# A change to a kernel

A Trainium2 kernel in raw Bass. Each change is traced through the code before it is run; then its result is given, and at the end why.

## The inputs

From the reference program:

~~~python
D_MODEL = 2048
BATCH = 1
SEQ = 256
DEPTH = 1
N_DIFF_HEADS = 8
DIFF_QK_DIM = 64
DIFF_V_DIM = 2 * DIFF_QK_DIM
N_DSA_HEADS = 8
DSA_HEAD_DIM = 128
N_IDX_HEADS = 16
IDX_DIM = 64
INDEX_TOPK = 256
D_FF = ((8 * D_MODEL // 3 + 255) // 256) * 256
ROPE_THETA = 500000.0
ROPE_FRACTION = 4
Q_BLOCK = 128
ADA_CHUNKS = 6
RMS_EPS = 1e-6
DIFF_Q = N_DIFF_HEADS * 2 * DIFF_QK_DIM
DIFF_K = N_DIFF_HEADS * 2 * DIFF_QK_DIM
DIFF_V = N_DIFF_HEADS * DIFF_V_DIM
DSA_Q = N_DSA_HEADS * DSA_HEAD_DIM
DSA_K = DSA_HEAD_DIM
DSA_V = DSA_HEAD_DIM
IDX_Q = N_IDX_HEADS * IDX_DIM
IDX_K = IDX_DIM
IDX_W = N_IDX_HEADS
PROJ_SIZES = (DIFF_Q, DIFF_K, DIFF_V, DSA_Q, DSA_K, DSA_V, IDX_Q, IDX_K, IDX_W)
PROJ_TOTAL = sum(PROJ_SIZES)
MIX_WIDTH = DIFF_V + N_DSA_HEADS * DSA_HEAD_DIM
N_HEADS = 16
QK_NOPE_DIM = 128
ROPE_DIM = 64
V_HEAD_DIM = 128
Q_LORA_RANK = 512
KV_LORA_RANK = 512
MLA_WIDTH = N_HEADS * V_HEAD_DIM
CONV_WIDTH = D_MODEL
CONV_K = 3
ROPE_THETA_2 = 10000.0
BLOCK_Q = 128
def setup_inputs(seed=0):
    out = dict(first_inputs(seed))
    for name, value in second_inputs(seed + 1).items():
        if name != "x":
            out[name + "_2"] = value
    return out
def setup_inputs(seed=0):
    import zlib
    import numpy as np
    out = dict(_drawn_inputs(seed))
    spreads = {}
    factors = {'lambda_q1': 8.0, 'q_a_norm_g_2': 8.0, 'kv_a_norm_g_2': 8.0, 'post_norm_g_2': 4.022}
    for name, (base, spread) in spreads.items():
        noise = np.random.default_rng([zlib.crc32(name.encode()), seed]).standard_normal(out[name].shape)
        drawn = base * np.exp(spread * noise) if base else spread * noise
        out[name] = __import__('jax').numpy.asarray(drawn.astype(out[name].dtype))
    for name, factor in factors.items():
        out[name] = (out[name] * factor).astype(out[name].dtype)
    return out
~~~

## The kernel

This version passes the check below. Parts that the changes do not touch are left out, as marked.

~~~python
from contextlib import ExitStack
import numpy as np
import concourse.bass as bass
from concourse import mybir
P = 128
D = 2048
KD = D // P
S = 256
FF = 5632
EPS = 1e-6
NEG = -1e30
MARK = -3e38
# ... lines 13 to 19 left out
W_IN = 5456
C_DQ, C_DK, C_DV, C_SQ, C_SK, C_SV, C_IQ, C_IK, C_IW = 0, 1024, 2048, 3072, 4096, 4224, 4352, 5376, 5440
W_IN2 = 15424
B_QA, B_KV, B_KR, B_Z, B_CIN, B_BG, B_CG, B_ZC, B_GM, B_GC = (
# ... lines 24 to 26 left out
NRAW = 4
# ... lines 28 to 43 left out
    def op(self, fn, *tokens):
        self.wait(*tokens)
        self.n += 1
        fn(self.eng).then_inc(self.sem, 1)
        return self.sem, self.n
class DmaQueue(Queue):
    def __init__(self, eng):
        self.eng, self.passed, self.count = eng, {}, {}
    def load(self, sem, fn, *tokens):
        self.wait(*tokens)
# ... lines 54 to 60 stand in the diff
        self.Ex = sb("Ex_" + name, [P, 768])
        self.ET = sb("ET_" + name, [P, 768])
        self.sm = sb("sm_" + name, [P, 4, 4])
        self.rt = sb("rt_" + name, [P, 4, nrope])
        self.q_free = self.ex_free = self.et_free = self.sm_free = self.rt_free = None
def chunk_plan():
    plan = []
    def lin(w, k0, c0, n):
        plan.append(("lin", w, k0, c0, n))
    def win_cols(cg):
# ... lines 71 to 78 stand in the diff
    rest = [("ada", g, j) for g in range(8, 20) for j in range(4)]
    for cg in W_IN_ORDER:
        for q in range(4):
            lin("w_in", 4 * q, *win_cols(cg))
# ... lines 83 to 98 stand in the diff
    assert not rest
    rest = [("ada", g, j) for g in range(20, 24) for j in range(4)]
    for third in ((0, 4), (4, 8), (8, 11)):
        for cg in range(*third):
            for w in ("w_gate", "w_up"):
                for q in range(4):
                    lin(w, 4 * q, 512 * cg, 512)
                    if rest:
                        plan.append(rest.pop(0))
# ... lines 108 to 114 stand in the diff
        for j in range(2):
            if j == 0:
                for q in range(4):
                    lin("w_in_2", 4 * q, B_Z + 512 * i, 512)
            lin("w_q_b_2", 0, 384 * (2 * i + j), 384)
            lin("w_kv_b_2", 0, 512 * (2 * i + j), 512)
            if j == 0:
                for q in range(4):
                    lin("w_in_2", 4 * q, B_GM + 512 * i, 512)
    for i in range(4):
        for q in range(4):
            lin("w_o_mla_2", 4 * q, 512 * i, 512)
    for i in range(4):
        for b in (B_CIN, B_CG, B_BG, B_ZC):
            for q in range(4):
                lin("w_in_2", 4 * q, b + 512 * i, 512)
    for i in range(4):
        for q in range(4):
            lin("w_in_2", 4 * q, B_GC + 512 * i, 512)
# ... lines 134 to 139 left out
def build(nc, A, out, debug=None):
    ctx = ExitStack()
    with ctx:
        scope = [ctx]
        def sb(name, shape, dt=F32):
            return scope[-1].enter_context(nc.sbuf_tensor(name, shape, dt))
# ... lines 146 to 152 left out
            (nc.tensor, "s_pe"), (nc.scalar, "s_act"), (nc.vector, "s_dve"), (nc.gpsimd, "s_pool")))
        sp = DmaQueue(nc.sync)
        s_raw = [sem(f"s_raw{i}") for i in range(NRAW)]
        s_const, s_rows, s_b24, s_pos, s_lam, s_g, s_spill, s_back, s_out = (
            sem(n) for n in ("s_const", "s_rows", "s_b24", "s_pos", "s_lam", "s_g", "s_spill", "s_back", "s_out"))
        s_g2, s_g3, s_brows = sem("s_g2"), sem("s_g3"), sem("s_brows")
        s_x = [sem("s_x0"), sem("s_x1")]
        s_end = [sem(f"s_end{i}") for i in range(4)]
        raw = sb("raw", [P, NRAW, 4, 512])
        whi = sb("whi", [P, NHL, 2, 512], F32R)
        wlo = sb("wlo", [P, NHL, 2, 512], F32R)
        Ahi = sb("Ahi", [P, KD, S], F32R)
        Alo = sb("Alo", [P, KD, S], F32R)
# ... lines 166 to 168 left out
        ident, cmask, ones, invf = const[:, 0:128], const[:, 128:256], const[:, 256:384], const[:, 384:440]
# ... lines 170 to 172 left out
        cs = sb("cs", [P, 16])
# ... lines 174 to 178 left out
        modT = sb("modT", [P, 96])
# ... lines 180 to 183 left out
        bank = [ctx.enter_context(nc.psum_tensor(f"bank{i}", [P, 512], F32)) for i in range(8)]
        lin_bank = [(bank[0], bank[1]), (bank[2], bank[3])]
        lin_free = [[], []]
        misc = [(bank[i], None) for i in range(4, 8)]
        lanes = [[], []]
        def acquire():
            while not misc:
                tick()
            return misc.pop(0)
        def have(n):
            while len(misc) < n:
                yield
        def release(b, *tokens):
            misc.append((b, list(tokens)))
        def tick():
            for jobs in lanes:
                if jobs:
                    try:
                        next(jobs[0])
                    except StopIteration:
                        jobs.pop(0)
        def finish_side():
            while any(lanes):
                tick()
        plan = chunk_plan()
# ... lines 209 to 221 stand in the diff
        cs_tok = [None]
# ... lines 223 to 229 stand in the diff
            else:
                _, w, k0, c0, n = item
                m = A[w][0] if len(A[w].shape) == 3 else A[w]
                src = m.rearrange("(k p) n -> p k n", p=P)[:, k0:k0 + 4, c0:c0 + n]
            dst = raw[:, c % NRAW, :, 0:n]
            chunk_tok[c] = sp.load(s_raw[c % NRAW], lambda e: e.dma_start(dst, src), *free)
        def ada_step(c):
            _, g, j = plan[c]
            if j == 0:
                ada_set[g] = len(ada_order) % 2
                ada_order.append(g)
                if len(ada_order) > 2:
                    ada_take(ada_order[-3])
            s = ada_set[g]
            for jj in range(4):
                k = 4 * j + jj
                w = raw[:, c % NRAW, jj, :]
                a = acc[0][:, s, jj % 2, :]
                col = cs[:, k:k + 1]
                if k < 2:
                    t = dve.op(lambda e, a=a, w=w, col=col: e.tensor_scalar(a, w, col, None, ALU.mult),
                               chunk_tok[c], cs_tok[0], ada_free[s])
                else:
                    t = dve.op(lambda e, a=a, w=w, col=col: e.scalar_tensor_tensor(
                        out=a, in0=w, scalar=col, in1=a, op0=ALU.mult, op1=ALU.add),
                        chunk_tok[c], ada_half[g, jj % 2])
                ada_half[g, jj % 2] = t
            if j == 3:
# ... lines 258 to 263 stand in the diff
            i = st["lin"]
            st["lin"] += 1
            r = raw[:, c % NRAW, 2 * h:2 * h + 2, 0:n]
            hi, lo = whi[:, i % NHL, :, 0:n], wlo[:, i % NHL, :, 0:n]
            free = used[i - NHL] if i >= NHL else None
            t = act.op(lambda e: e.activation(hi, r, ACT.Copy), chunk_tok[c], free)
            q = pool if pool_lo[0] and i % pool_lo[0] == 1 else dve
            t2 = q.op(lambda e: e.tensor_tensor(lo, r, hi.bitcast(F32), ALU.subtract), t, free)
            split[u] = (i, t, t2)
            return [t2]
        half_tok = {}
        def process_units(upto):
# ... lines 276 to 284 stand in the diff
            tok = None
            for h in range(2):
                c, hh = u = lin_units[st["use"]]
                assert plan[c] == ("lin", w, k0, c0, n) and hh == h, (plan[c], w, k0, c0, n)
                ahead = lin_units[min(st["use"] + AHEAD, len(lin_units) - 1)]
                process_units(unit_at[ahead])
                i, t_hi, t_lo = split[u]
                def mm(e, i=i, h=h):
                    for kk in range(2):
                        k = k0 + 2 * h + kk - kbase
                        for tb in range(2):
                            o = lin_bank[s][tb][:, 0:n]
                            xs = slice(tb * P, tb * P + P)
                            a_hi, a_lo = hi_a[:, k, xs], lo_a[:, k, xs]
                            w_hi, w_lo = whi[:, i % NHL, kk, 0:n], wlo[:, i % NHL, kk, 0:n]
                            beg, end = first and h == 0 and kk == 0, last and h == 1 and kk == 1
                            e.matmul(o, a_hi, w_hi, start=beg, stop=False)
                            e.matmul(o, a_hi, w_lo, start=False, stop=False)
                            ins = e.matmul(o, a_lo, w_hi, start=False, stop=end)
                    return ins
                tok = pe.op(mm, t_hi, t_lo, ready, lin_free[s] if first and h == 0 else None)
                used[i] = tok
                st["use"] += 1
                for _ in range(ticks):
                    tick()
            return tok
# ... lines 311 to 314 left out
        def group(w, c0, n, act_hl, ready, ks=(0, 4, 8, 12), kbase=0, ticks=1):
            s = next_set()
            for j, k0 in enumerate(ks):
                r = ready[(k0 - kbase) // 4] if isinstance(ready, list) else ready
# ... lines 319 to 326 stand in the diff
        bT = sb("bT", [P, 96])
        phase()
        rows = sb("rows", [P, P])
        brows = sb("brows", [96, P])
# ... lines 331 to 337 left out
        ldot = sb("ldot", [P, 2])
        lexp = sb("lexp", [P, 2])
# ... lines 340 to 345 stand in the diff
            t_rows = sp.load(s_rows, lambda e, r0=r0, n=n, src=src: e.dma_start(
# ... lines 347 to 359 stand in the diff
        t_id = dve.op(lambda e: e.tensor_copy(identb[:, :], ident), t_const)
        t_mask = dve.op(lambda e: e.tensor_copy(cmaskb[:, :], cmask), t_const)
        t_eps = dve.op(lambda e: e.memset(eps[:, :], EPS))
        b, f = acquire()
        t = pe.op(lambda e: e.transpose(b[:, 0:NROW], rows[0:NROW, :], ident[0:NROW, 0:NROW]), t_rows, t_const, f)
        t_cols = dve.op(lambda e: e.tensor_copy(cols[:, :], b[:, 0:NROW]), t)
        release(b, t_cols)
        b, f = acquire()
        t = pe.op(lambda e: e.transpose(b[:, 0:96], brows[:, :], ident[0:96, 0:96]), t_brows, t_const, f)
        t_bT = dve.op(lambda e: e.tensor_copy(bT[:, :], b[:, 0:96]), t)
        release(b, t_bT)
        t = act.op(lambda e: e.activation(sig[:, :], cols[:, R_C:R_C + 16], ACT.Sigmoid), t_cols)
        cs_tok[0] = dve.op(lambda e: e.tensor_tensor(cs[:, :], cols[:, R_C:R_C + 16], sig[:, :], ALU.mult), t)
# ... lines 373 to 381 left out
        for tb in range(2):
# ... lines 383 to 409 left out
        def row_rstd(src, n, tb, junk, *tokens):
            t = act.op(lambda e: e.activation(junk, src, ACT.Square, accum_out=ssq[:, tb, 0:1]), rs_free[tb], *tokens)
            t = act.op(lambda e: e.activation(ssq[:, tb, 1:2], ssq[:, tb, 0:1], ACT.Sqrt, bias=eps[:, :],
                                              scale=1.0 / n), t, t_eps)
            return dve.op(lambda e: e.reciprocal(rstd[:, tb:tb + 1], ssq[:, tb, 1:2]), t)
# ... lines 415 to 420 left out
        def turn_block(src, ksrc, tokens):
            b, f = acquire()
            def tr(e):
                for kk in range(2):
                    for tb in range(2):
                        ins = e.transpose(b[:, kk * S + tb * P:kk * S + tb * P + P], src(ksrc + kk, tb), ident)
                return ins
# ... lines 428 to 476 left out
        def ada_cols(g):
            b, f = acquire()
            s = ada_set[g]
            def tr(e):
                for fb in range(4):
                    fs = slice(fb * P, fb * P + P)
                    ins = e.transpose(b[:, fs], acc[0][:, s, 0, fs], ident)
                return ins
            t = pe.op(tr, ada_tok[g], f)
            ada_free[s] = [t]
            o = modT[:, 4 * g:4 * g + 4]
            t = dve.op(lambda e: e.tensor_reduce(o, b[:, :].rearrange("p (f k) -> p f k", k=P), AX_X, ALU.add), t)
            release(b, t)
            return dve.op(lambda e: e.tensor_tensor(o, o, bT[:, 4 * g:4 * g + 4], ALU.add), t, t_bT)
        def ada_rows(g, n, *tokens):
            b, f = acquire()
            s = ada_set[g]
            def mm(e):
                e.matmul(b[:, :], ones, acc[0][:, s, 0, :], start=True, stop=False)
                return e.matmul(b[:, :], ident[0:24, g:g + 1].to_broadcast([24, P]), b24[:, :], start=False, stop=True)
            t = pe.op(mm, ada_tok[g], t_b24, f)
            ada_free[s] = [t]
            gq = G[:, 512 * n:512 * n + 512]
            t = dve.op(lambda e: e.tensor_tensor(gq, gq, b[:, :], ALU.mult), t, *tokens)
# ... lines 501 to 507 stand in the diff
            if 8 <= g < 12 or g >= 20:
                mod_tok[g] = ada_rows(g, g % 4, t_g)
# ... lines 510 to 519 stand in the diff
        A_tok = [None] * 4
        first_sets = (0, 1)
# ... lines 522 to 530 stand in the diff
                in1=cols[:, R_G1 + 4 * q:R_G1 + 4 * q + 4], op0=ALU.add, op1=ALU.mult), *tm)
            A_tok[q] = operand_shifted((Ahi, Alo), tmpA, 4 * q, lambda k, tb: xn[:, tb, k * P:k * P + P],
                               lambda k: gs[:, k:k + 1], lambda k: modT[:, k:k + 1], t, *xn_tok)
            for s, cg in ((0, 8), (1, 9)):
                first[s] = lin_chunk("w_in", 4 * q, cg * 512, 512, (Ahi, Alo), A_tok[q], s, q == 0, q == 3)
# ... lines 536 to 538 left out
        P1 = sb("P1", [P, 2, W_IN])
# ... lines 540 to 547 left out
        skT = sb("skT", [P, S])
        rl = sb("rl", [P, 768])
        sqj = sb("sqj", [P, P])
        lane = [Lane(sb, "a", 256), Lane(sb, "b", 256)]
        P_tok = {}
        alt = [0]
        def evac_P1(cg, s, t):
            c0, n = cg * 512, min(512, W_IN - cg * 512)
# ... lines 556 to 561 left out
        def rope(buf, tb, c0, h, d, half, tcol, ln, *tokens):
            v = buf[:, tb, c0:c0 + h * d].rearrange("p (h d) -> p h d", d=d)
            x1, x2 = v[:, :, 0:half], v[:, :, half:2 * half]
            c = cos[:, tb, tcol:tcol + half].unsqueeze(1).broadcast_to([P, h, half])
            s = sin[:, tb, tcol:tcol + half].unsqueeze(1).broadcast_to([P, h, half])
            r = [ln.rt[:, i, 0:h * half].rearrange("p (h d) -> p h d", d=half) for i in range(4)]
            for o, a, b in ((r[0], x1, c), (r[1], x2, s), (r[2], x2, c), (r[3], x1, s)):
                t = dve.op(lambda e, o=o, a=a, b=b: e.tensor_tensor(o, a, b, ALU.mult), t_trig, ln.rt_free, *tokens)
            dve.op(lambda e: e.tensor_tensor(x1, r[0], r[1], ALU.subtract), t)
            ln.rt_free = dve.op(lambda e: e.tensor_tensor(x2, r[2], r[3], ALU.add), t)
            return ln.rt_free
        def turn_pair(dst, src, tokens, free):
            b, f = acquire()
            def tr(e):
                for tb in range(2):
                    ins = e.transpose(b[:, tb * P:tb * P + P], src(tb), ident)
                return ins
            t = pe.op(tr, f, t_const, *tokens)
            t = act.op(lambda e: e.activation(dst, b[:, 0:S], ACT.Copy), t, free)
            release(b, t)
            return t
        def attend(ln, maps, scale, masks, ready, done):
# ... lines 584 to 586 left out
            def sc(e):
                for tb in (1, 0):
# ... lines 589 to 592 left out
                    k0, mk = masks(tb)
                    for m in range(2):
                        ins = e.matmul(bk[m][0][:, part[tb]][:, k0:P * (tb + 1)], identb[:, :], mk,
# ... lines 596 to 615 left out
        def weigh(ln, nm, values, done, *tokens):
            yield from have(nm)
            bt = [acquire() for _ in range(nm)]
            def tr(e):
                for m in range(nm):
                    x0 = 384 * m
                    e.transpose(bt[m][0][:, 0:128], ln.Ex[:, x0 + 256:x0 + 384], ident)
                    e.transpose(bt[m][0][:, 128:256], ln.Ex[:, x0:x0 + 128], ident)
                    ins = e.transpose(bt[m][0][:, 256:384], ln.Ex[:, x0 + 128:x0 + 256], ident)
                return ins
            t = pe.op(tr, *[f for _, f in bt], *tokens)
            ln.ex_free = t
            toks = []
            for m in range(nm):
                o, i = ln.ET[:, m * 384:m * 384 + 384], bt[m][0][:, 0:384]
                if m == 0:
                    toks.append(act.op(lambda e, o=o, i=i: e.activation(o, i, ACT.Copy), t, ln.et_free))
                else:
# ... lines 634 to 639 stand in the diff
                for m in range(nm):
                    e.matmul(b[:, m * P:m * P + P], ln.ET[:, m * 384:m * 384 + 128], values(m, 0),
                             start=True, stop=True)
                    o = b[:, (nm + m) * P:(nm + m) * P + P]
                    e.matmul(o, ln.ET[:, m * 384 + 128:m * 384 + 256], values(m, 0), start=True, stop=False)
                    ins = e.matmul(o, ln.ET[:, m * 384 + 256:m * 384 + 384], values(m, 1), start=False, stop=True)
                return ins
            t = pe.op(pv, f, toks)
            ln.et_free = t
            done.append((b, t))
            yield
        def causal(tb):
            return P * tb, cmaskb[:, :]
# ... lines 653 to 665 stand in the diff
            rl_free = None
            for hp in range(8):
                q = ln.qT[:, 0, :]
                yield from have(1)
                t_q = turn_pair(q, lambda tb, hp=hp: P1[:, tb, C_IQ + 128 * hp:C_IQ + 128 * hp + 128], t, ln.q_free)
                yield
                yield from have(2)
                bk = [acquire(), acquire()]
                def lg(e):
# ... lines 675 to 677 left out
                    for m in range(2):
                        r = slice(64 * m, 64 * m + 64)
                        ins = e.matmul(bk[m][0][:, 256:384], q[r, 0:128], ikT[r, 0:128], start=True, stop=True)
                    return ins
                t1 = pe.op(lg, bk[0][1], bk[1][1], t_q, t_ik)
# ... lines 683 to 687 left out
                for m in range(2):
                    h = 2 * hp + m
                    for tb in range(2):
# ... lines 691 to 697 left out
                        else:
                            t_acc[tb] = dve.op(lambda e, o=o, i=i, col=col: e.scalar_tensor_tensor(
                                out=o, in0=i, scalar=col, in1=o, op0=ALU.mult, op1=ALU.add), t1, t_acc[tb])
# ... lines 701 to 703 left out
            for tb in range(2):
                n = P * (tb + 1)
                d = isc[:, tb, P * tb:n]
                t = dve.op(lambda e, d=d: e.tensor_tensor(d, d, cmask, ALU.add), t_acc[tb], t_const)
# ... lines 708 to 715 left out
                t = dve.op(lambda e, w=w, tb=tb: e.tensor_tensor(w[:, P * tb:P * tb + P], w[:, P * tb:P * tb + P],
                                                               cmask, ALU.add), t)
# ... lines 718 to 730 stand in the diff
                    yield from have(1)
                    t_q.append(turn_pair(ln.qT[:, m, :], lambda tb, m=m, c0=c0: P1[:, tb, c0 + 128 * m:c0 + 128 * m + 128],
                                         t, ln.q_free))
                yield
# ... lines 735 to 741 stand in the diff
                b, t1 = got[0]
                o = P1[:, :, c0:c0 + 256].rearrange("p t (m d) -> p t m d", m=2)
                i = b[:, :].rearrange("p (t m d) -> p t m d", t=2, m=2)
                r = ln.sm[:, 1, :].rearrange("p (t m) -> p t m", t=2).unsqueeze(3).broadcast_to([P, 2, 2, P])
                t1 = dve.op(lambda e: e.tensor_tensor(o, i, r, ALU.mult), t1, done[1], *t_q)
                release(b, t1)
                mix_tok["s", hp] = ln.sm_free = t1
                yield
        dk_tok = {}
        def differential(ln, heads):
            lo, hi = heads[0], heads[-1] + 1
            cg = lo // 4
            t = []
# ... lines 755 to 761 stand in the diff
                t_q = []
                for i, c in enumerate((c0, C_DK + 128 * h)):
                    yield from have(1)
                    t_q.append(turn_pair(ln.qT[:, i, :], lambda tb: P1[:, tb, c:c + 128], t, ln.q_free))
                yield
                done = []
                maps = [lambda tb, r=slice(64 * m, 64 * m + 64): [
                    (ln.qT[r, 0, tb * P:tb * P + P], ln.qT[r, 1, 0:P * tb + P])] for m in range(2)]
                yield from attend(ln, maps, 0.125, causal, t_q, done)
                ln.q_free = done[0]
                t1 = dve.op(lambda e: e.tensor_scalar(ln.sm[:, 0, 0:1], ln.sm[:, 1, 1:2], neglam, None, ALU.mult),
                            done[1], t_lamb)
                t1 = dve.op(lambda e: e.tensor_scalar(ln.sm[:, 0, 1:2], ln.sm[:, 1, 3:4], neglam, None, ALU.mult), t1)
                for tb in range(2):
                    e1, e2 = (ln.Ex[:, 0:256], ln.Ex[:, 384:640]) if tb else (ln.Ex[:, 256:384], ln.Ex[:, 640:768])
                    t2 = dve.op(lambda e, e1=e1, tb=tb: e.tensor_scalar(
                        e1, e1, ln.sm[:, 1, 2 * tb:2 * tb + 1], None, ALU.mult), t1)
# ... lines 779 to 784 stand in the diff
                b, t1 = got[0]
                o = P1[:, :, c0:c0 + 128]
                t1 = dve.op(lambda e: e.tensor_copy(o, b[:, 0:256].rearrange("p (t d) -> p t d", t=2)), t1, *t_q)
                release(b, t1)
                for tb in range(2):
                    t2 = act.op(lambda e, tb=tb, h=h: e.activation(
                        sqj[:, :], P1[:, tb, c0:c0 + 128], ACT.Square, accum_out=ss16[:, tb, h, 0:1]), t1, sq_free[0])
# ... lines 792 to 796 left out
            for tb in range(2):
                o = P1[:, tb, C_DQ + 128 * lo:C_DQ + 128 * hi].rearrange("p (h d) -> p h d", d=128)
                r = ss16[:, tb, lo:hi, 0].unsqueeze(2).broadcast_to([P, len(heads), P])
                t2 = dve.op(lambda e, o=o, r=r: e.tensor_tensor(o, o, r, ALU.mult), t1)
            mix_tok["d", lo] = t2
            yield
        pool_lo[0] = 2
        act.wait(t_trig, t_lamb, A_tok[3])
        dve.wait(t_trig, t_lamb, A_tok[3])
# ... lines 806 to 821 stand in the diff
        end_in = last_in
        mixA = [None] * 4
        def mix_operand(k0, *tokens):
            def col(k):
                return (C_DQ if k < 8 else C_SQ - 1024) + k * P
# ... lines 827 to 846 stand in the diff
                i = lin_bank[s][tb][:, :]
                o = y[:, tb, 512 * g:512 * g + 512]
                t1 = act.op(lambda e, i=i, o=o, tb=tb: e.activation(o, i, ACT.Square, accum_out=ssq[:, tb, g:g + 1]), t)
                toks.append(dve.op(lambda e, i=i, o=o: e.tensor_tensor(o, i, G[:, 512 * g:512 * g + 512], ALU.mult),
                                   t1, G_tok))
            lin_free[s] = toks
            return toks
        def post_finish(y, toks, dst, *tokens):
            t = dve.op(lambda e: e.tensor_reduce(rstd[:, 0:2], ssq[:, :, :], AX_X, ALU.add), toks)
# ... lines 856 to 858 left out
            for tb in range(2):
                for q in range(4):
                    cq = slice(512 * q, 512 * q + 512)
                    r[tb].append(dve.op(lambda e: e.scalar_tensor_tensor(
                        out=dst[:, tb, cq], in0=y[:, tb, cq], scalar=rstd[:, tb:tb + 1], in1=x[:, tb, cq],
                        op0=ALU.mult, op1=ALU.add), t, *tokens))
            return r
# ... lines 866 to 876 stand in the diff
        assert len(G_tok) == 4
        x_tok = post_finish(y1, y_tok, x)
        end_o = t
        end_phase()
        t_g = sp.load(s_g2, lambda e: e.dma_start(G[:, :], A["g_ffn_post"][0:1, :].broadcast_to([P, D])), y_tok)
        G_tok.clear()
        t_gs = dve.op(lambda e: e.scalar_tensor_tensor(
            out=gs[:, :], in0=modT[:, 64:80], scalar=1.0, in1=cols[:, R_G2:R_G2 + 16], op0=ALU.add, op1=ALU.mult),
            [mod_tok[g] for g in range(12, 20)])
# ... lines 886 to 889 left out
        xn_tok = normed(x, xn, x_tok)
        for q in range(4):
            A_tok[q] = operand_shifted((Ahi, Alo), tmpB, 4 * q, lambda k, tb: xn[:, tb, k * P:k * P + P],
                               lambda k: gs[:, k:k + 1], lambda k: modT[:, 48 + k:49 + k], t_gs, *xn_tok, free=end_o)
# ... lines 894 to 914 left out
        for n3, third in enumerate(thirds):
# ... lines 916 to 935 left out
            ks = tuple(4 * cg for cg in range(*third))
# ... lines 937 to 958 left out
        x_tok = post_finish(y2, [z for q in y_tok for z in q], x)
# ... lines 960 to 965 left out
        for tb in range(2):
# ... lines 967 to 974 left out
        free3 = A_tok[3]
        act.wait(free3)
        dve.wait(free3)
# ... lines 978 to 983 left out
        zb = sb("zb", [P, 2, 2, 512])
        qb = sb("qb", [P, 2, 2, 384])
        kvb = sb("kvb", [P, 2, 2, 512])
        krb = sb("krb", [P, 2, 2, 64])
# ... lines 988 to 990 left out
        lnC = Lane(sb, "c", 64)
        lnC.q_free = lnC.ex_free = lnC.et_free = free3
# ... lines 993 to 1016 stand in the diff
                c, sn = (v.unsqueeze(1).broadcast_to([P, 2, 32]) for v in (c, sn))
                r = [ln.rt[:, i, 0:64].rearrange("p (h d) -> p h d", d=32) for i in range(4)]
# ... lines 1019 to 1023 left out
            ln.rt_free = dve.op(lambda e: e.tensor_tensor(o2, r[2], r[3], ALU.add), t)
            return ln.rt_free
        for tb in range(2):
            x1, x2 = krb[:, tb, 0, 0:32], krb[:, tb, 0, 32:64]
            t = rope32(lnC, x1, x2, x1, x2, tb, *toks)
            t_kr = dve.op(lambda e, tb=tb: e.tensor_copy(krb[:, tb, 1, :], krb[:, tb, 0, :]), t)
        t_kr = turn_pair(krT[:, :], lambda tb: krb[:, tb, :, :].rearrange("p a d -> p (a d)"), [t_kr], free3)
        L_tok = []
        for i, r0 in enumerate((R_QA, R_KVA)):
            for j in (0, 2):
                sc = [cols[:, r0 + k:r0 + k + 1] for k in (j, j + 1)]
                t = operand_pair((Lhi[:, 4 * i:4 * i + 4, :], Llo[:, 4 * i:4 * i + 4, :]), j,
                                 lambda k, tb: zb[:, i, tb, k * P:k * P + P], sc, [low_tok[i, 0], low_tok[i, 1]], free3)
# ... lines 1037 to 1040 left out
        def mla_pair(ln, i, j):
            n = 2 * i + j
            s = n % 2
            qv = [qb[:, s, tb, :].rearrange("p (h d) -> p h d", d=192) for tb in range(2)]
# ... lines 1045 to 1058 stand in the diff
            yield
            maps = [lambda tb, m=m: [
                (ln.qT[:, m, tb * P:tb * P + P], kT[:, m, 0:P * tb + P]),
                (qrT[64 * m:64 * m + 64, tb * P:tb * P + P], krT[64 * m:64 * m + 64, 0:P * tb + P])] for m in range(2)]
            done = []
            yield from attend(ln, maps, 192 ** -0.5, causal, [*t_t, t_kr], done)
            ln.q_free = done[0]
            got = []
            yield from weigh(ln, 2, lambda m, kb: kv[kb][:, m, 128:256], got, done[0])
# ... lines 1068 to 1070 left out
            t1 = dve.op(lambda e: e.tensor_tensor(O[:, :, :, :], b[:, :].rearrange("p (t m d) -> p t m d", t=2, m=2), r,
                                                  ALU.mult), t1, done[1], O_free[0])
            ln.sm_free = t1
            release(b, t1)
# ... lines 1075 to 1080 stand in the diff
            O_free[0] = tt
            k = 4 * i + 2 * j
            t1 = split_into((Bhi, Blo), k, 2, b[:, :].rearrange("p (k t) -> p k t", k=2), tt, free3)
            release(b, t1)
# ... lines 1085 to 1088 left out
        def z_group(i):
            s, t = group("w_in_2", B_Z + 512 * i, 512, (Ahi, Alo), A_tok)
            toks = []
            for tb in range(2):
                toks.append(act.op(lambda e: e.activation(zb[:, i % 2, tb, :], lin_bank[s][tb][:, :], ACT.Silu),
                                   t, head_free["z"][i % 2]))
            lin_free[s] = toks
            z_tok[i] = toks[-1]
        def g_group(i):
            s, t = group("w_in_2", B_GM + 512 * i, 512, (Ahi, Alo), A_tok)
# ... lines 1099 to 1237 left out
        x_tok = post_finish(y3, y_tok, x, *t_back)
# ... lines 1239 to 1241 left out
        sp.wait(*last)
# ... lines 1243 to 1273 left out
~~~

## The check

Each version is built for the chip and then run in the instruction-level simulator with its race detector on. The run must end, and the outputs must be finite and agree with the reference within bounds. A version can fail by a data race, a semaphore race, a deadlock, NaN or inf, wrong values, a read of memory that it has not written, or a refusal by the build. The simulator fills memory that was never written with NaN and refuses most reads of bytes that still belong to an earlier tile. The race detector takes semaphore waits and drains, with what follows from them, as order. Queue order serves between TensorE's matmuls and transposes, except in the row-tile case below; on another engine it does not order a compute instruction's write after an earlier compute instruction's read, whatever the distance. It also counts as data races, when nothing orders them, two engines on one PSUM bank and 32-partition quadrant, reads included; two matmuls from different row tiles of one tiling mode into one bank and quadrant; and two Pool instructions in which different Q7 cores both read or both write the same 16 partitions, the cores being counted from each operand's start partition. A wait on an engine's compute instruction covers its earlier compute instructions. Most reads of SBUF or PSUM bytes last written under another tensor's name are refused, padding included.

## Change 1, to the kernel above

~~~diff
--- before.py
+++ after.py
@@ -54,7 +54,7 @@
         self.count[id(sem)] = self.count.get(id(sem), 0) + 16
         fn(self.eng).then_inc(sem, 16)
         return sem, self.count[id(sem)]
-W_IN_ORDER = (10, 6, 7, 4, 0, 2, 5, 1, 3)
+W_IN_ORDER = (10, 0, 2, 4, 6, 1, 3, 5, 7)
 class Lane:
     def __init__(self, sb, name, nrope):
         self.qT = sb("qT_" + name, [P, 2, S])
@@ -71,8 +71,8 @@
         return cg * 512, min(512, W_IN - cg * 512)
     for q in range(6):
         if q < 4:
-            for g in (4 + q, q):
-                plan.extend(("ada", g, j) for j in range(4))
+            for j in range(4):
+                plan += [("ada", 4 + q, j), ("adap", q, j)]
         if 1 <= q < 5:
             for cg in (8, 9):
                 lin("w_in", 4 * (q - 1), *win_cols(cg))
@@ -83,16 +83,16 @@
             if rest:
                 plan.append(rest.pop(0))
     for g in (0, 1):
-        for k0 in (8, 12, 0):
+        for k0 in (0, 4, 8):
             lin("w_o", k0, 512 * g, 512)
             if rest:
                 plan.append(rest.pop(0))
     for g in (0, 1):
-        lin("w_o", 4, 512 * g, 512)
+        lin("w_o", 12, 512 * g, 512)
         if rest:
             plan.append(rest.pop(0))
     for g in (2, 3):
-        for k0 in (8, 12, 0, 4):
+        for k0 in (0, 4, 8, 12):
             lin("w_o", k0, 512 * g, 512)
             if rest:
                 plan.append(rest.pop(0))
@@ -108,7 +108,7 @@
         for g in range(4):
             for cg in range(*third):
                 lin("w_down", 4 * cg, 512 * g, 512)
-    for c0, n in ((B_QA, 512), (B_KV, 512), (B_KR, 64)):
+    for c0, n in ((B_QA, 512), (B_KV, 288), (B_KV + 288, 288)):
         for q in range(4):
             lin("w_in_2", 4 * q, c0, n)
     for i in range(4):
@@ -209,13 +209,14 @@
         chunk_tok = {}
         units = []
         for c, item in enumerate(plan):
-            units += [(c, 0)] if item[0] == "ada" else [(c, 0), (c, 1)]
+            units += [(c, 0), (c, 1)] if item[0] == "lin" else [(c, 0)]
         st = {"dma": 0, "unit": 0, "lin": 0, "use": 0}
         split = {}
         used = {}
         lin_units = [u for u in units if plan[u[0]][0] == "lin"]
         unit_at = {u: i for i, u in enumerate(units)}
         ada_set, ada_order, ada_half = {}, [], {}
+        row_bank, row_tok, arow_free = {}, {}, [None]
         ada_tok = {}
         ada_free = [[], []]
         acc = [None]
@@ -223,7 +224,7 @@
         pool_lo = [0]
         def load_chunk(c, *free):
             item = plan[c]
-            if item[0] == "ada":
+            if item[0] != "lin":
                 _, g, j = item
                 src = A["w_ada"][0].rearrange("(k p) n -> p k n", p=P)[:, 4 * j:4 * j + 4, 512 * g:512 * g + 512]
                 n = 512
@@ -258,6 +259,33 @@
                 a, b = acc[0][:, s, 0, :], acc[0][:, s, 1, :]
                 ada_tok[g] = dve.op(lambda e: e.tensor_tensor(a, a, b, ALU.add), t, ada_half[g, 0])
             return t
+        def ada_pe_step(c):
+            _, g, j = plan[c]
+            if j == 0:
+                row_bank[g] = acquire()
+            b, f = row_bank[g]
+            def mm(e):
+                for jj in range(4):
+                    k = 4 * j + jj
+                    ins = e.matmul(b[0:1, :], cs[:, k:k + 1], raw[:, c % NRAW, jj, :], start=(k == 0), stop=(k == 15))
+                return ins
+            t = pe.op(mm, chunk_tok[c], cs_tok[0], f)
+            if j == 3:
+                row_tok[g] = act.op(lambda e: e.activation(arow[0:1, :], b[0:1, :], ACT.Copy), t, arow_free[0])
+                release(b, row_tok[g])
+            return t
+        def ada_pe_cols(g):
+            b, f = acquire()
+            def tr(e):
+                for fb in range(4):
+                    ins = e.matmul(b[:, fb:fb + 1], arow[0:1, fb * P:fb * P + P], ones[0:1, 0:1], start=True, stop=True)
+                return ins
+            t = pe.op(tr, row_tok[g], f)
+            arow_free[0] = t
+            t = dve.op(lambda e: e.tensor_tensor(modT[:, 4 * g:4 * g + 4], b[:, 0:4], bT[:, 4 * g:4 * g + 4], ALU.add),
+                       t, t_bT)
+            release(b, t)
+            return t
         def split_unit(u):
             c, h = u
             n = plan[c][4]
@@ -276,9 +304,10 @@
             while st["unit"] <= upto and st["unit"] < len(units):
                 c, h = u = units[st["unit"]]
                 st["unit"] += 1
-                done = [ada_step(c)] if plan[c][0] == "ada" else split_unit(u)
+                kind = plan[c][0]
+                done = split_unit(u) if kind == "lin" else [ada_step(c) if kind == "ada" else ada_pe_step(c)]
                 half_tok.setdefault(c, []).extend(done)
-                if (plan[c][0] == "ada" or h == 1) and c + NRAW < len(plan):
+                if (kind != "lin" or h == 1) and c + NRAW < len(plan):
                     load_chunk(c + NRAW, half_tok[c])
         def lin_chunk(w, k0, c0, n, act_hl, ready, s, first, last, kbase=0, ticks=1):
             hi_a, lo_a = act_hl
@@ -319,8 +348,6 @@
                 t = lin_chunk(w, k0, c0, n, act_hl, r, s, j == 0, j == len(ks) - 1, kbase, ticks)
             return s, t
         t_const = sp.load(s_const, lambda e: e.dma_start(const[:, :], A["consts"]))
-        for c in range(NRAW):
-            load_chunk(c)
         phase()
         acc[0] = sb("acc", [P, 2, 2, 512])
         b24 = sb("b24", [24, 512])
@@ -340,6 +367,7 @@
         sig = sb("sig", [P, 16])
         xn = sb("xn", [P, 2, D])
         tmpA = sb("tmpA", [P, 2, 4, S])
+        arow = sb("arow", [1, 512])
         for r0, n, src in ((R_C, 16, A["c"][0]), (R_G1, 16, A["g_attn_pre"][0]), (R_G2, 16, A["g_ffn_pre"][0]),
                            (R_G3, 16, A["pre_norm_g_2"]), (R_QA, 4, A["q_a_norm_g_2"]),
                            (R_KVA, 4, A["kv_a_norm_g_2"]), (R_SUB, 1, A["g_diff_sub"][0])):
@@ -347,13 +375,17 @@
                 rows[r0:r0 + n, :], src.rearrange("(r n) -> r n", n=P)))
         t_rows = sp.load(s_rows, lambda e: e.dma_start(
             rows[R_CW:R_CW + 48, :], A["conv_w_2"].rearrange("k (r n) -> (k r) n", n=P)))
+        t_brows = sp.load(s_brows, lambda e: e.dma_start(brows[:, :], A["b_ada"].rearrange("a (g n) -> (a g) n", n=P)))
+        for c in range(2):
+            load_chunk(c)
+        x_tok = [sp.load(s_x[tb], lambda e, tb=tb: e.dma_start(x[:, tb, :], A["x"][0, tb * P:tb * P + P, :]))
+                 for tb in range(2)]
+        for c in range(2, NRAW):
+            load_chunk(c)
         for i, name in enumerate(("positions", "positions_2")):
             t_pos = sp.load(s_pos, lambda e, i=i, name=name: e.dma_start(
                 pos[:, 2 * i:2 * i + 2], A[name].rearrange("a (t p) -> p (a t)", p=P),
                 allow_slow_non_contiguous=True))
-        t_brows = sp.load(s_brows, lambda e: e.dma_start(brows[:, :], A["b_ada"].rearrange("a (g n) -> (a g) n", n=P)))
-        x_tok = [sp.load(s_x[tb], lambda e, tb=tb: e.dma_start(x[:, tb, :], A["x"][0, tb * P:tb * P + P, :]))
-                 for tb in range(2)]
         for i, name in enumerate(("lambda_q1", "lambda_k1", "lambda_q2", "lambda_k2")):
             t_lam = sp.load(s_lam, lambda e, i=i, name=name: e.dma_start(
                 lraw[:, i, :], A[name][0:1, :].broadcast_to([P, 64])))
@@ -501,7 +533,7 @@
             release(b, t)
             return t
         G_tok = []
-        mod_tok = {}
+        mod_tok, ada_seen = {}, set()
         def ada_take(g):
             if g in mod_tok:
                 return
@@ -510,10 +542,11 @@
                 G_tok.append(mod_tok[g])
             else:
                 mod_tok[g] = ada_cols(g)
-        def ada_poll():
+        def ada_poll(now=False):
             for g in ada_order:
-                if g in ada_tok:
+                if g in ada_tok and (now or g in ada_seen):
                     ada_take(g)
+            ada_seen.update(ada_tok)
         t_b24 = sp.load(s_b24, lambda e: e.dma_start(b24[:, :], A["b_ada"].rearrange("a (g n) -> (a g) n", n=512)))
         t_g = sp.load(s_g, lambda e: e.dma_start(G[:, :], A["g_attn_post"][0:1, :].broadcast_to([P, D])))
         xn_tok = normed(x, xn, [[x_tok[0]] * 4, [x_tok[1]] * 4])
@@ -522,9 +555,9 @@
         first = {}
         gs_tok = {}
         for q in range(4):
-            process_units(unit_at[next(u for u in units if plan[u[0]] == ("ada", q, 3))])
-            ada_poll()
-            tm = mod_tok[4 + q], mod_tok[q]
+            process_units(unit_at[next(u for u in units if plan[u[0]] == ("adap", q, 3))])
+            ada_poll(now=True)
+            tm = mod_tok[4 + q], ada_pe_cols(q)
             ks = slice(4 * q, 4 * q + 4)
             t = dve.op(lambda e, ks=ks, q=q: e.scalar_tensor_tensor(
                 out=gs[:, ks], in0=modT[:, 16 + 4 * q:20 + 4 * q], scalar=1.0,
@@ -634,6 +667,7 @@
                     toks.append(dve.op(lambda e, o=o, i=i: e.tensor_copy(o, i), t, ln.et_free))
                 release(bt[m][0], toks[-1])
             yield
+            yield
             yield from have(1)
             b, f = acquire()
             def pv(e):
@@ -653,13 +687,16 @@
         bias_tok, w_tok = [], {}
         def indexer(ln):
             t = [rope(P1, tb, C_IQ, 17, 64, 8, 0, ln, P_tok[8], P_tok[9], P_tok[10]) for tb in range(2)]
-            yield
+            t_sk = [rope(P1, tb, C_SK, 1, 128, 16, 8, ln, P_tok[8]) for tb in range(2)]
             t_w = [dve.op(lambda e, tb=tb: e.tensor_scalar(w32[:, tb, :], P1[:, tb, C_IW:C_IW + 16], 1.0 / 32.0, None,
                                                            ALU.mult), P_tok[10]) for tb in range(2)]
             for tb in range(2):
                 for i in range(2):
                     t2 = dve.op(lambda e, tb=tb, i=i: e.tensor_copy(ik2[:, tb, i, :], P1[:, tb, C_IK:C_IK + 64]), *t)
-            yield from have(1)
+            yield
+            yield
+            yield from have(2)
+            sk_tok.append(turn_pair(skT[:, :], lambda tb: P1[:, tb, C_SK:C_SK + 128], t_sk, None))
             t_ik = turn_pair(ikT[:, :], lambda tb: ik2[:, tb, :, :].rearrange("p a d -> p (a d)"), [t2], None)
             yield
             t_acc = [None, None]
@@ -718,13 +755,16 @@
                 t = dve.op(lambda e, w=w, tb=tb, n=n: e.tensor_copy(bias[:, tb, 0:n], w), t)
                 yield
             bias_tok.append(t)
-        mix_tok = {}
-        def sparse(ln):
-            t = [rope(P1, tb, C_SQ, 9, 128, 16, 8, ln, P_tok[6], P_tok[7], P_tok[8]) for tb in range(2)]
-            yield from have(1)
-            t_k = turn_pair(skT[:, :], lambda tb: P1[:, tb, C_SK:C_SK + 128], t, None)
-            yield
-            for hp in range(4):
+        mix_tok, sk_tok = {}, []
+        def sparse(ln, pairs):
+            cg = 6 + pairs[0] // 2
+            n = 2 * len(pairs)
+            t = [rope(P1, tb, C_SQ + 256 * pairs[0], n, 128, 16, 8, ln, P_tok[cg]) for tb in range(2)]
+            yield
+            yield
+            while not bias_tok:
+                yield
+            for hp in pairs:
                 c0 = C_SQ + 256 * hp
                 t_q = []
                 for m in range(2):
@@ -735,7 +775,7 @@
                 done = []
                 maps = [lambda tb, m=m: [(ln.qT[:, m, tb * P:tb * P + P], skT[:, 0:P * tb + P])] for m in range(2)]
                 yield from attend(ln, maps, 128 ** -0.5, lambda tb: (0, bias[:, tb, 0:P * tb + P]),
-                                  [*t_q, t_k, bias_tok[0]], done)
+                                  [*t_q, sk_tok[0], bias_tok[0]], done)
                 ln.q_free = done[0]
                 got = []
                 yield from weigh(ln, 2, lambda m, kb: P1[:, kb, C_SV:C_SV + 128], got, done[0], P_tok[8])
@@ -755,7 +795,8 @@
             for tb in range(2):
                 for c0 in (C_DQ, C_DK):
                     t.append(rope(P1, tb, c0 + 128 * lo, 2 * len(heads), 64, 8, 0, ln,
-                                  P_tok[cg], P_tok[2 + cg], P_tok[4 + cg]))
+                                  P_tok[cg], P_tok[2 + cg]))
+            yield
             yield
             for h in heads:
                 c0 = C_DQ + 128 * h
@@ -779,6 +820,8 @@
                     t2 = dve.op(lambda e, e1=e1, e2=e2, tb=tb: e.scalar_tensor_tensor(
                         out=e1, in0=e2, scalar=ln.sm[:, 0, tb:tb + 1], in1=e1, op0=ALU.mult, op1=ALU.add), t2)
                 ln.sm_free = t2
+                while 4 + cg not in P_tok:
+                    yield
                 got = []
                 yield from weigh(ln, 1, lambda m, kb, h=h: P1[:, kb, C_DV + 128 * h:C_DV + 128 * h + 128], got, t2,
                                  P_tok[4 + cg])
@@ -806,16 +849,18 @@
         evac_P1(8, 0, first[0])
         evac_P1(9, 1, first[1])
         for cg in W_IN_ORDER:
-            s, t = group("w_in", cg * 512, min(512, W_IN - cg * 512), (Ahi, Alo), A_tok,
-                         ticks=2 if cg in (5, 1, 3) else 1)
+            s, t = group("w_in", cg * 512, min(512, W_IN - cg * 512), (Ahi, Alo), A_tok)
             evac_P1(cg, s, t)
             ada_poll()
             if cg == 10:
                 lanes[0].append(indexer(lane[0]))
-            if cg == 7:
-                lanes[0].append(sparse(lane[0]))
             if cg == 2:
                 lanes[1].append(differential(lane[1], range(0, 4)))
+            if cg == 6:
+                lanes[0].append(sparse(lane[0], (0, 1)))
+            if cg == 3:
+                for i in range(2):
+                    lanes[i].append(differential(lane[i], range(4 + 2 * i, 6 + 2 * i)))
             last_in = t
         finish_side()
         ada_poll()
@@ -827,20 +872,20 @@
             for k in (k0, k0 + 2):
                 mixA[k0 // 4] = operand_pair((Ahi, Alo), k, lambda k, tb: P1[:, tb, col(k):col(k) + P],
                                              [gsub[:, :]] if k0 < 8 else [None], [t_gsub, *tokens], end_in)
-        for hp in range(2):
-            mix_operand(8 + 4 * hp, mix_tok["s", 2 * hp], mix_tok["s", 2 * hp + 1])
         mix_operand(0, mix_tok["d", 0])
+        mix_operand(4, mix_tok["d", 4], mix_tok["d", 6])
+        mix_operand(8, mix_tok["s", 0], mix_tok["s", 1])
         for i in range(2):
-            lanes[i].append(differential(lane[i], range(4 + 2 * i, 6 + 2 * i)))
+            lanes[i].append(sparse(lane[i], (2 + i,)))
         sets = []
         for g in (0, 1):
             s = next_set()
             sets.append(s)
-            for k0 in (8, 12, 0):
-                lin_chunk("w_o", k0, 512 * g, 512, (Ahi, Alo), mixA[k0 // 4], s, k0 == 8, False, ticks=2)
+            for k0 in (0, 4, 8):
+                lin_chunk("w_o", k0, 512 * g, 512, (Ahi, Alo), mixA[k0 // 4], s, k0 == 0, False)
             ada_poll()
         finish_side()
-        mix_operand(4, mix_tok["d", 4], mix_tok["d", 6])
+        mix_operand(12, mix_tok["s", 2], mix_tok["s", 3])
         def post_group(y, g, s, t, first_sum):
             toks = []
             for tb in range(2):
@@ -866,11 +911,11 @@
         y1 = P1[:, :, 1024:3072]
         y_tok = []
         for g in (0, 1):
-            t = lin_chunk("w_o", 4, 512 * g, 512, (Ahi, Alo), mixA[1], sets[g], False, True)
+            t = lin_chunk("w_o", 12, 512 * g, 512, (Ahi, Alo), mixA[3], sets[g], False, True)
             ada_poll()
             y_tok += post_group(y1, g, sets[g], t, g == 0)
         for g in (2, 3):
-            s, t = group("w_o", 512 * g, 512, (Ahi, Alo), mixA, ks=(8, 12, 0, 4))
+            s, t = group("w_o", 512 * g, 512, (Ahi, Alo), mixA)
             ada_poll()
             y_tok += post_group(y1, g, s, t, False)
         pool_lo[0] = 0
@@ -993,24 +1038,28 @@
         qrT = sb("qrT", [P, S])
         O = sb("O2", [P, 2, 2, P])
         low_tok = {}
-        for i, c0 in enumerate((B_QA, B_KV)):
-            s, t = group("w_in_2", c0, 512, (Ahi, Alo), A_tok)
-            toks = []
+        def low_norm(i, toks):
             for tb in range(2):
-                o, p = zb[:, i, tb, :], lin_bank[s][tb][:, :]
-                toks.append(act.op(lambda e, o=o, p=p: e.activation(o, p, ACT.Copy), t, free3))
-            lin_free[s] = toks
-            for tb in range(2):
-                t1 = row_rstd(zb[:, i, tb, :], 512, tb, kvb[:, 0, tb, :], toks[tb])
-                low_tok[i, tb] = dve.op(lambda e, i=i, tb=tb: e.tensor_scalar(
+                t1 = row_rstd(zb[:, i, tb, :], 512, tb, kvb[:, 0, tb, :], toks)
+                low_tok[i, tb] = dve.op(lambda e: e.tensor_scalar(
                     zb[:, i, tb, :], zb[:, i, tb, :], rstd[:, tb:tb + 1], None, ALU.mult), t1)
                 rs_free[tb] = low_tok[i, tb]
-        s, t = group("w_in_2", B_KR, 64, (Ahi, Alo), A_tok)
+        s, t = group("w_in_2", B_QA, 512, (Ahi, Alo), A_tok)
+        toks = [act.op(lambda e: e.activation(zb[:, 0, tb, :], lin_bank[s][tb][:, :], ACT.Copy), t, free3)
+                for tb in range(2)]
+        lin_free[s] = toks
+        low_norm(0, toks)
+        s, t = group("w_in_2", B_KV, 288, (Ahi, Alo), A_tok)
+        lin_free[s] = [act.op(lambda e: e.activation(zb[:, 1, tb, 0:288], lin_bank[s][tb][:, 0:288], ACT.Copy), t, free3)
+                       for tb in range(2)]
+        s, t = group("w_in_2", B_KV + 288, 288, (Ahi, Alo), A_tok)
         toks = []
         for tb in range(2):
-            o, p = krb[:, tb, 0, :], lin_bank[s][tb][:, 0:64]
-            toks.append(act.op(lambda e, o=o, p=p: e.activation(o, p, ACT.Copy), t, free3))
+            for o, p in ((zb[:, 1, tb, 288:512], lin_bank[s][tb][:, 0:224]),
+                         (krb[:, tb, 0, :], lin_bank[s][tb][:, 224:288])):
+                toks.append(act.op(lambda e: e.activation(o, p, ACT.Copy), t, free3))
         lin_free[s] = toks
+        low_norm(1, toks)
         def rope32(ln, x1, x2, o1, o2, tb, *tokens):
             c, sn = cos[:, tb, 24:56], sin[:, tb, 24:56]
             if len(x1.shape) == 3:
@@ -1045,14 +1094,13 @@
             kv = [kvb[:, s, tb, :].rearrange("p (h d) -> p h d", d=256) for tb in range(2)]
             t = [rope32(ln, qv[tb][:, :, 128:160], qv[tb][:, :, 160:192], qrb[:, tb, :, 0:32], qrb[:, tb, :, 32:64], tb,
                         q_tok[n], ln.q_free, free3) for tb in range(2)]
-            yield
             t_t = []
             for m in range(2):
-                yield from have(1)
+                yield from have(2)
                 t_t.append(turn_pair(ln.qT[:, m, :], lambda tb, m=m: qv[tb][:, m, 0:128], [q_tok[n]], ln.q_free))
-                yield from have(1)
                 t_t.append(turn_pair(kT[:, m, :], lambda tb, m=m: kv[tb][:, m, 0:128], [kv_tok[n]], ln.q_free))
-                yield
+                if m == 0:
+                    yield
             yield from have(1)
             t_t.append(turn_pair(qrT[:, :], lambda tb: qrb[:, tb, :, :].rearrange("p h d -> p (h d)"), t, ln.q_free))
             head_free["q"][s] = t_t[-1]
@@ -1075,6 +1123,7 @@
             z = zb[:, i % 2, :, 256 * j:256 * j + 256].rearrange("p t (m d) -> p t m d", m=2)
             t1 = dve.op(lambda e: e.tensor_tensor(O[:, :, :, :], O[:, :, :, :], z, ALU.mult), t1, z_tok[i])
             head_free["z"][i % 2] = [t1]
+            yield
             yield
             yield from have(1)
             b, tt = turn_block(lambda m, tb: O[:, tb, m, :], 0, [t1])
~~~

### Trace

Step 1. Hunks in order.
- W_IN_ORDER is permuted.
- The plan gets "adap" items for g 0..3, interleaved with "ada" 4..7. The w_o k0 order becomes 0, 4, 8, 12. B_KV/B_KR become two 288-wide groups.
- The unit list, load_chunk and process_units learn the third kind.
- New names: row_bank, row_tok, arow_free, ada_pe_step (a misc bank, raw, cs, PE), ada_pe_cols (arow, modT[:, 0:16]), and arow [1, 512].
- First chunk loads and the x, brows and pos loads are reordered.
- ada_poll acts one call late unless now=True. The first loop uses ada_pe_cols(q).
- weigh, indexer, sparse and differential get new yields. skT moves into the indexer, and sparse is split by pairs.
- Lane scheduling, mix_operand order and the w_o groups change.
- zb/krb evacuation is rearranged, and the scaling of zb goes through low_norm. mla_pair yields change.

Step 2. W_IN_ORDER and P_tok. Order 10, 0, 2, 4, 6, 1, 3, 5, 7. The indexer needs P_tok 8, 9, 10, all set when it is appended. differential(0..3) ropes after cg 2, and before its values read P1 it loops `while 4 + cg not in P_tok: yield`. sparse(0,1) is appended after cg 6, columns 3072..3583, group 6. The second differentials, appended after cg 3, use P_tok[1], P_tok[3], and wait for 5. All keys exist when read.

Step 3. The w_o plan against its use. Plan: g 0,1 with k0 0, 4, 8, then 12 for each, then g 2,3 with all four. Use: the same loops, then `lin_chunk("w_o", 12, ...)`, then group with default ks. The assertion in lin_chunk holds. mixA[0..2] are made before the first groups, mixA[3] after finish_side.

Step 4. Does the delayed poll lose a modulation group? "rest" has 48 items; 36 go with w_in, if its left-out line pops one per chunk, and 12 with w_o: 6 + 2 + 4, ending after g = 2. The use of g = 2's last half looks AHEAD, past ("ada", 19, 3), so the poll after g = 2 puts 19 into ada_seen and the poll after g = 3 takes it. mod_tok 12..19 exists for t_gs. The G rows 8..11 come much earlier, so `assert len(G_tok) == 4` stands.

Step 5. ada_pe_step operands. Stationary cs[:, k:k+1] is [128, 1], moving raw [128, 512], both fp32 in SBUF; the output b[0:1, :] is one 2 KiB bank. start is at k = 0 and stop at k = 15. Any other PE work between the j steps would use other banks, because row_bank[g] stays out of misc until the release after j = 3. The raw slot is refilled behind the returned PE token through half_tok. This part is ordered.

Step 6. arow is one row buffer. Writer: `row_tok[g] = act.op(... activation(arow[0:1, :], b[0:1, :] ...), t, arow_free[0])`. Reader: `t = pe.op(tr, row_tok[g], f)`, which then sets `arow_free[0] = t`. This is safe only if ada_pe_cols(g) is emitted before the step of ("adap", g+1, 3). The question is where that step is emitted.

Plan by hand:
- q=0: ada 4 / adap 0, no lin.
- q=1: ada 5 / adap 1, then w_in k0=0 for cg 8, 9, lin units 0..3.
- q=2: ada 6 / adap 2, then k0=4, lin units 4..7.
- q=3: ada 7 / adap 3, then units 8..11.

First trip of the kernel loop, q=0: process_units stops at ("adap", 0, 3). ada_pe_cols(0) is emitted, and arow_free[0] = T0. lin_chunk cg 8, h 0 has use = 0, and its look-ahead emits at least up to unit 0, so adap 1 is emitted: ACT writes row 1 into arow after T0. The last half of cg 9 has use = 3, and `ahead = lin_units[min(st["use"] + AHEAD, ...)]` is unit 3 + AHEAD.

Step 7. AHEAD's value is left out. Any value of 1 or more makes that unit 4 or later, which lies after every ("adap", 2, j). A look-ahead of zero would contradict its name and its use. So within trip q=0, adap 2 is emitted whole, and its ACT copy to arow waits for adap 2's matmul and for arow_free[0], still T0. ada_pe_cols(1) has not been emitted; it comes in trip q=1. ACT may therefore put row 2 over row 1 before it is read.

Step 8. Can some other wait order the ACT write against the PE read in ada_pe_cols(1)?
- Write after read: the write waits for adap 2's matmul, issued on PE before ada_pe_cols(1), and for T0. Neither covers the later read.
- Read after write: the read waits for row_tok[1], an earlier ACT count, and for f. Misc is a FIFO of four banks. When adap 2's bank R is released it goes to the back: X, Y, Z, R. In trip q=1, `ada_poll(now=True)` finds 5 and 6 in ada_tok and takes X and Y, then ada_pe_cols(1) takes Z. Z's release token is older than R's.
- ada_cols(6) makes PE wait on ada_tok[6], a DVE op from ("ada", 6, 3), emitted before ("adap", 2, 3), so it does not cover the ACT copy either. The matmuls for unit 3 wait on splits made before.

The copy into arow and the K=1 matmuls reading arow are unordered on two engines. The Trainium skill's overview ("Trainium Architecture — The Big Picture") says that engines run in parallel and synchronize only through semaphores. Even if the detector missed it, the read would mostly find row 2 and modT[:, 4:8] would be wrong. The q=2 trip repeats this with adap 3.

Step 9. ada_pe_cols itself: arow[0:1, 128 columns] against ones[0:1, 0:1] gives b[:, fb:fb+1]. Each has start=True on different columns and accumulates nothing later, so cleared bits do no harm. The DVE add has one PSUM input. Legal.

Step 10. Lane liveness. sparse loops on bias_tok, but sparse for pairs (0, 1) sits behind the indexer in lanes[0], which finishes, and the later two are appended after `finish_side()` has run the indexer to its end. have(2) before the two turn_pair calls in the indexer covers both acquires, each released at once. In mla_pair have(2) does the same. Startup holds at most row_bank plus one transpose bank of the four. No hang appears.

Step 11. low_norm. zb[:, 1, tb, 0:288] is written by ACT earlier than the copies in toks, and a wait on an ACT count covers its earlier ones. Widths: 224 + 288 = 512, and 224:288 is 64 for krb. The plan's two groups of 288 match. This hunk is closed by `low_norm(1, toks)` taking all four tokens.

Step 12. Ranking. The arow overwrite is met in the startup phase, and no printed wait orders it in either direction, so it should appear as a data race before any value comparison. Wrong values come second, as the effect of the same fault. The only unseen input is AHEAD being at least 1.

Verdict before the run: it fails with a data race (chance of passing: 5 in 100).

### Result

The version failed with a data race.

~~~text
RaceCondition: Single-core race (core 0)
READ(arow) without proper synchronization with prior op WRITE(arow) which is Activation instruction #22, but this READ is only synchronized with Activation instructions through #21.
Prior Instruction I-477 : ACT Activation wait:S[s_pe]>=20 out=[dt.float32@arow_set:[[512, 1], [1, 512]]] in=[dt.float32@bank4_set:[[512, 1], [1, 512]], 0, 1, 0] func=ActivationFunctionType.Copy  update:S[s_act]++1
Current Instruction I-538 :  PE Matmult out=[dt.float32@bank7_set:[[512, 128], [1, 1]]] in=[dt.float32@const_set+256:[[440, 1], [1, 1]], dt.float32@arow_set:[[512, 1], [1, 128]]] start_tensor_calc=True stop_tensor_calc=True tile_size=(32, 128) tile_position=(0, 0) 
~~~

## Trying a fix

Steps 6 to 8 found this. WRITE(arow), Activation #22 (I-477), is the look-ahead's next row copy; the PE read I-538 waits only through #21. A repair must emit each row's transposing matmuls before the next copy; doing so in `ada_pe_step` holds for any AHEAD.

~~~diff
--- before.py
+++ after.py
@@ -217,5 +217,5 @@
         unit_at = {u: i for i, u in enumerate(units)}
         ada_set, ada_order, ada_half = {}, [], {}
-        row_bank, row_tok, arow_free = {}, {}, [None]
+        row_bank, row_tok, col_tok, arow_free = {}, {}, {}, [None]
         ada_tok = {}
         ada_free = [[], []]
@@ -274,4 +274,5 @@
                 row_tok[g] = act.op(lambda e: e.activation(arow[0:1, :], b[0:1, :], ACT.Copy), t, arow_free[0])
                 release(b, row_tok[g])
+                col_tok[g] = ada_pe_cols(g)
             return t
         def ada_pe_cols(g):
@@ -558,5 +559,5 @@
             process_units(unit_at[next(u for u in units if plan[u[0]] == ("adap", q, 3))])
             ada_poll(now=True)
-            tm = mod_tok[4 + q], ada_pe_cols(q)
+            tm = mod_tok[4 + q], col_tok[q]
             ks = slice(4 * q, 4 * q + 4)
             t = dve.op(lambda e, ks=ks, q=q: e.scalar_tensor_tensor(
~~~

Each row is now read as soon as it is copied, so `arow_free[0]` holds that row's own reader when the next copy is issued, and the read waits for its own `row_tok[g]`. The extra bank is acquired after the row bank is released, with no lane job running, and every wait names an instruction emitted earlier, so no deadlock follows. No memory is added. The remaining risk is a second fault in the rearranged lanes that the startup race hid. Chance of passing: 80 in 100.

The patched version passed the check.

The run confirms that the copy and its reader in `arow` are ordered and that no further fault shows in the simulator; nothing was run on a chip. The patch cures the fault. It gives up an overlap: PE now waits for the row's ACT copy inside `ada_pe_step` before its later work. A slice of `arow` per g, written in `ada_pe_step` and read in `ada_pe_cols`, would be another place to mend. So the "must" in the paragraph before the patch is too strict: the reader has to come before the next copy only while all rows share one slot.

## Why change 1 failed

The deciding rule, on the Trainium skill's overview page, is that engines run in parallel and synchronize only through semaphores. Before the change, g 0 to 3 went through `ada_step`, which calls `ada_take(ada_order[-3])` before it reuses one of two `acc` sets, so the reader's token in `ada_free[s]` existed before the next write. A chip would be harmed too: row 2 could enter `modT[:, 4:8]` (not run).

The trace in hindsight. The trace reached the real cause, and steps 6 to 8 decided it. Step 8's bank order X, Y, Z, R agrees with the message: row copy from bank4, reader in bank7. Its remark that unit 3's matmuls wait on earlier splits agrees with coverage through #21. Rechecked: 36 + 12 = 48 rest items, 224 + 288 = 512.

Steps 4 and 7 rest on `AHEAD`, whose value is left out. The race is what step 7 predicts for a look-ahead that passes adap 2. Step 4 is wrong to call the w_in pop line left out: the lines `if rest:` and `plan.append(rest.pop(0))` stand as context at the head of the hunk at line 83 and pop one item per chunk, so its count of 36 holds. The patched version leaves the lane, polling, w_o and `low_norm` changes of steps 2 to 4, 10 and 11 as they are, so those doubts close for the simulator.

To carry over. When a producer is emitted by a look-ahead and its consumer by a later loop trip, count how many producers are emitted before each consumer and compare that with the buffer's slots. A free token that the consumer sets does not protect that consumer's read if the next write to the same slot is emitted before the consumer.
